# A change to a kernel

A Trainium2 kernel in Tile. Each change is traced through the code before it is run; then its result is given, and at the end why.

## The inputs

From the reference program:

~~~python
D_MODEL = 1024
BATCH = 1
SEQ = 512
DEPTH = 2
CHUNK = 64
D_MIX = D_MODEL
GLA_DV = 96
GLA_DK = 48
GLA_WIDTH = 3 * D_MODEL // 8
GLA_HEADS = GLA_WIDTH // GLA_DV
GLA_KEY_WIDTH = GLA_HEADS * GLA_DK
GLA_GATE_RANK = 16
GLA_GATE_TAU = 16.0
CONV_WIDTH = D_MODEL // 4
CONV_KERNEL = 31
ATT_HEAD_DIM = 64
ATT_WIDTH = 3 * D_MODEL // 8
ATT_HEADS = ATT_WIDTH // ATT_HEAD_DIM
ATT_LEFT_CHUNKS = 8
ATT_BAND_CHUNKS = ATT_LEFT_CHUNKS + 1
ATT_BAND = ATT_BAND_CHUNKS * CHUNK
MAX_REL_DIST = 128
N_REL = 2 * MAX_REL_DIST + 1
D_FF = 4 * D_MODEL
EPS = 1e-6
NEG_INF = -1e30
IN_SIZES = (
    GLA_KEY_WIDTH,
    GLA_KEY_WIDTH,
    GLA_WIDTH,
    GLA_WIDTH,
    GLA_GATE_RANK,
    2 * CONV_WIDTH,
    ATT_WIDTH,
    ATT_WIDTH,
    ATT_WIDTH,
)
D_IN = int(sum(IN_SIZES))
IN_SPLITS = [int(s) for s in np.cumsum(IN_SIZES)[:-1]]
kernel_name = "hybrid_gla_conformer_chunkattn_encoder"
_first_inputs = setup_inputs
_narrow_inputs = setup_inputs
~~~

The reference program's inputs, by name, type and shape:

~~~text
x: float32 [1, 512, 1024]
norm_mix: float32 [2, 1024]
w_in: float32 [2, 1024, 2832]
w_gla_gate: float32 [2, 16, 192]
b_gla_gate: float32 [2, 192]
gla_norm: float32 [2, 384]
w_dw: float32 [2, 31, 256]
b_dw: float32 [2, 256]
conv_ln_g: float32 [2, 256]
conv_ln_b: float32 [2, 256]
rel_bias: float32 [2, 6, 257]
w_out: float32 [2, 1024, 1024]
norm_ffn: float32 [2, 1024]
w_up: float32 [2, 1024, 4096]
w_down: float32 [2, 4096, 1024]
norm_final: float32 [1024]
~~~

## The kernel

This version passes the check below.

~~~python
from contextlib import ExitStack, nullcontext
import concourse.bass as bass
import concourse.tile as tile
from concourse import mybir
from concourse._compat import with_exitstack
F32 = mybir.dt.float32
F32R = mybir.dt.float32r
AF = mybir.ActivationFunctionType
ALU = mybir.AluOpType
AX = mybir.AxisListType
P = 128
DM = 1024
T = 512
NT = T // P
KT = DM // P
DEPTH = 2
CHUNK = 64
NCH = T // CHUNK
GH, GDK, GDV = 4, 48, 96
GP = 64
GTAU = 16.0
CW, CK = 256, 31
AH, AD = 6, 64
FF = 4 * DM
EPS = 1e-6
NEG = -1e30
MAXREL = 128
N_IN, N_UP = 9, 32
OUT_K = ((5, 6, 3, 4), (0, 1, 2, 7))
CHA = 192 + 288
CHB = 96 + 384
CHC = 384
NC3 = 3 * P
PAIRS0 = ((0, "vv"), (2, "pp"), (4, "pp"), (6, "pp"))
PAIRS1 = ((0, "v"), (1, "v"), (2, "pp"), (4, "vv"), (6, "pv"))
GRAIN = 2
SBUFS, RAWBUFS, HIBUFS = 61, 4, 4
PACE = (
    (0, 0, 0.2),
    (0, 0, 0.5),
    (0.25, 0, 0.4),
    (0.15, 0, 0.45),
    (0.3, 0.1, 0.55),
    (0.35, 0.4, 0.4),
    (0.4, 0.6, 0.8),
    (0.3, 0.35),
)
NWARM = 8
C_NM, C_NF, C_DW, C_BD, C_LG, C_LB, NCOL = 0, 8, 16, 78, 80, 82, 84
K_ID, K_TRI, K_IND, K_QS, NK = 0, 128, 256, 258, 259
@with_exitstack
def encoder_kernel(
    ctx: ExitStack,
    tc: tile.TileContext,
    xT: bass.AP,
    wc: bass.AP,
    wo: bass.AP,
    wm: bass.AP,
    wta: bass.AP,
    wtb: bass.AP,
    wtc: bass.AP,
    cols_d: bass.AP,
    wgate: bass.AP,
    gnorm: bass.AP,
    relx: bass.AP,
    nfin: bass.AP,
    consts: bass.AP,
    out: bass.AP,
):
    nc = tc.nc
    cp = ctx.enter_context(tc.tile_pool(name="cp", bufs=1))
    wp = ctx.enter_context(tc.tile_pool(name="wp", bufs=1))
    sp = ctx.enter_context(tc.tile_pool(name="sp", bufs=1))
    pp = ctx.enter_context(tc.tile_pool(name="pp", bufs=1, space=bass.MemoryType.PSUM))
    def s_tile(name, dt=F32):
        return sp.tile([P, T], dt, tag="s", bufs=SBUFS, name=name)
    def small(shape, name):
        return sp.tile(shape, F32, tag="sm", bufs=24, name=name)
    def mm_ps(name):
        return pp.tile([P, T], F32, tag="mm", bufs=3, name=name)
    def aux_ps(name):
        return pp.tile([P, T], F32, tag="aux", bufs=5, name=name)
    hT = [cp.tile([P, T], F32, name=f"hT{k}") for k in range(KT)]
    kc = cp.tile([P, NK], F32, name="kc")
    ones = cp.tile([P, P], F32, name="ones")
    ones_r = cp.tile([P, P], F32R, name="ones_r")
    tri_r = cp.tile([P, P], F32R, name="tri_r")
    nf = cp.tile([P, KT], F32, name="nf")
    eps = cp.tile([P, 1], F32, name="eps")
    ksp = [cp.tile([P, 2, GH, GP], F32, name=f"ksp{i}") for i in range(2)]
    hp = [cp.tile([P, CK - 1 + T], F32, name=f"hp{i}") for i in range(2)]
    ident = kc[:, K_ID : K_ID + P]
    tri = kc[:, K_TRI : K_TRI + P]
    ind = kc[:, K_IND : K_IND + 2]
    qsc = kc[:, K_QS : K_QS + 1]
    ahead = [False]
    def prep(src, n, name):
        raw = wp.tile([P, n], F32, tag="wraw", bufs=RAWBUFS, name=f"r_{name}")
        hi = wp.tile([P, n], F32R, tag="whi", bufs=HIBUFS, name=f"h_{name}")
        lo = wp.tile([P, n], F32R, tag="wlo", bufs=HIBUFS, name=f"l_{name}")
        with tc.high_priority() if ahead[0] else nullcontext():
            nc.sync.dma_start(out=raw, in_=src)
            nc.scalar.copy(out=hi, in_=raw)
            nc.vector.tensor_tensor(out=lo, in0=raw, in1=hi.bitcast(F32), op=ALU.subtract)
        return hi, lo
    def split(full, name):
        hi = s_tile(f"{name}h", F32R)
        lo = s_tile(f"{name}l", F32R)
        nc.scalar.copy(out=hi, in_=full)
        nc.vector.tensor_tensor(out=lo, in0=full, in1=hi.bitcast(F32), op=ALU.subtract)
        return hi, lo
    def spread(ps, w, full, name):
        hi, lo = split(full, name)
        nc.tensor.matmul(out=ps, lhsT=w, rhs=hi, start=True, stop=False)
        nc.tensor.matmul(out=ps, lhsT=w, rhs=lo, start=False, stop=True)
    def scaled_split(kt, gcol, name):
        hi = s_tile(f"{name}h", F32R)
        lo = s_tile(f"{name}l", F32R)
        nc.scalar.activation(out=hi, in_=hT[kt], func=AF.Copy, scale=gcol)
        nc.vector.scalar_tensor_tensor(
            out=lo, in0=hT[kt], scalar=gcol, in1=hi.bitcast(F32), op0=ALU.mult, op1=ALU.subtract
        )
        return hi, lo
    def add_square(kt, ss, name):
        if kt == 0:
            nc.scalar.activation(out=ss, in_=hT[kt], func=AF.Square)
        else:
            sq = s_tile(f"{name}sq")
            nc.scalar.activation(out=sq, in_=hT[kt], func=AF.Square)
            nc.vector.tensor_tensor(out=ss, in0=ss, in1=sq, op=ALU.add)
    def group(ps, w, x, kts, first, last, m=P, cols=slice(0, T)):
        hi, lo = w
        n = len(kts)
        for i, kt in enumerate(kts):
            xh, xl = (a[:, cols] for a in x[kt])
            sl = slice(i * m, (i + 1) * m)
            nc.tensor.matmul(out=ps, lhsT=hi[:, sl], rhs=xh, start=first and i == 0, stop=False)
            nc.tensor.matmul(out=ps, lhsT=hi[:, sl], rhs=xl, start=False, stop=False)
            nc.tensor.matmul(out=ps, lhsT=lo[:, sl], rhs=xh, start=False, stop=last and i == n - 1)
    def col_sums(src, name, w=ones):
        pc = aux_ps(f"{name}pc")
        for j in range(NT):
            nc.tensor.matmul(
                out=pc[:, j : j + 1], lhsT=src[:, j * P : (j + 1) * P], rhs=w[:, 0:1],
                start=True, stop=True,
            )
        return pc[:, 0:NT]
    def rsqrt(n, name, alloc=None, v=None, ps=None, scale=1.0):
        names = ("y", "t", "r") if ps is None else ("y", "t", "r", "v")
        y, t, r, *rest = (
            (alloc(f"{name}{i}") if alloc else small([P, n], f"{name}{i}"))[:, 0:n] for i in names
        )
        if v is None:
            v = rest[0]
            nc.scalar.activation(out=t, in_=ps, func=AF.Ln, scale=scale, bias=eps)
            nc.vector.tensor_scalar(
                out=v, in0=ps, scalar1=scale, scalar2=EPS, op0=ALU.mult, op1=ALU.add
            )
        else:
            nc.scalar.activation(out=t, in_=v, func=AF.Ln)
        nc.scalar.activation(out=y, in_=t, func=AF.Exp, scale=-0.5)
        nc.vector.scalar_tensor_tensor(out=r, in0=y, scalar=-0.5, in1=y, op0=ALU.mult, op1=ALU.mult)
        nc.vector.tensor_tensor(out=r, in0=r, in1=v, op=ALU.mult)
        nc.vector.scalar_tensor_tensor(out=r, in0=r, scalar=1.5, in1=y, op0=ALU.add, op1=ALU.mult)
        return r
    def bcast(c, name):
        dg = s_tile(f"{name}dg")
        for j in range(NT):
            nc.vector.tensor_scalar(
                out=dg[:, j * P : (j + 1) * P], in0=ident, scalar1=c[:, j : j + 1],
                scalar2=None, op0=ALU.mult,
            )
        pb = aux_ps(f"{name}pb")
        nc.tensor.matmul(out=pb, lhsT=ones, rhs=dg, start=True, stop=True)
        return pb
    def bcast_sb(c, name):
        pb = bcast(c, name)
        rb = s_tile(f"{name}rb")
        nc.scalar.copy(out=rb, in_=pb)
        return rb
    def log_sigmoid(z, n, name):
        t = s_tile(f"{name}t")
        nc.scalar.activation(out=t[:, :n], in_=z, func=AF.Abs)
        nc.scalar.activation(out=t[:, :n], in_=t[:, :n], func=AF.Exp, scale=-1.0)
        nc.scalar.activation(out=t[:, :n], in_=t[:, :n], func=AF.Ln, bias=1.0)
        ls = s_tile(f"{name}ls")
        nc.vector.scalar_tensor_tensor(
            out=ls[:, :n], in0=z, scalar=0.0, in1=t[:, :n], op0=ALU.min, op1=ALU.subtract
        )
        return ls
    def sigmoid(z, n, name):
        ls = log_sigmoid(z, n, name)
        nc.scalar.activation(out=ls[:, :n], in_=ls[:, :n], func=AF.Exp)
        return ls
    class Steps:
        def __init__(self, gen):
            self.gen, self.due = gen, 0.0
        def go(self, n):
            self.due += n
            while self.due >= 1.0:
                self.due -= 1.0
                next(self.gen, None)
        def finish(self):
            for _ in self.gen:
                pass
    def products_us(n):
        return n * T * 3 / 2400.0
    nc.scalar.preload_act_table_set("natural_log_exp_and_others")
    nc.vector.memset(ones, 1.0)
    nc.vector.memset(eps, EPS)
    nc.vector.tensor_copy(out=ones_r, in_=ones)
    warm = aux_ps("warm")
    for i in range(NWARM):
        nc.tensor.matmul(out=warm[:, 0:P], lhsT=ones, rhs=ones, start=i == 0, stop=i == NWARM - 1)
    for i in range(2):
        nc.gpsimd.memset(ksp[i], 0.0)
        nc.gpsimd.memset(hp[i][:, 0 : CK - 1], 0.0)
    halves = (slice(0, T // 2), slice(T // 2, T))
    def final_norm(ss, c):
        n = T // 2
        nm_ = f"nf{c.start}"
        sq = s_tile(f"{nm_}sq")
        nc.scalar.activation(out=sq[:, c], in_=hT[KT - 1][:, c], func=AF.Square)
        pb = aux_ps(f"{nm_}pb")
        nc.tensor.matmul(out=pb[:, 0:n], lhsT=ones, rhs=ss[:, c], start=True, stop=False)
        nc.tensor.matmul(out=pb[:, 0:n], lhsT=ones, rhs=sq[:, c], start=False, stop=True)
        return rsqrt(n, nm_, s_tile, ps=pb[:, 0:n], scale=1.0 / DM)
    def final_scale(r, c, pairs):
        n = T // 2
        nm_ = f"nf{c.start}"
        for m0, engines in pairs:
            k = len(engines)
            o = s_tile(f"{nm_}o{m0}")
            for i in range(k):
                m = m0 + i
                oi = o[:, i * n : (i + 1) * n]
                if engines[i] == "p":
                    hn = s_tile(f"{nm_}h{m}")
                    nc.scalar.activation(
                        out=hn[:, 0:n], in_=hT[m][:, c], func=AF.Copy, scale=nf[:, m : m + 1]
                    )
                    nc.gpsimd.tensor_tensor(out=oi, in0=hn[:, 0:n], in1=r, op=ALU.mult)
                else:
                    nc.vector.scalar_tensor_tensor(
                        out=oi, in0=hT[m][:, c], scalar=nf[:, m : m + 1], in1=r,
                        op0=ALU.mult, op1=ALU.mult,
                    )
            nc.sync.dma_start(
                out=out[m0 : m0 + k, :, c].rearrange("m p t -> p m t"),
                in_=o[:, 0 : k * n].rearrange("p (m t) -> p m t", t=n),
            )
    x = [None] * KT
    ss = None
    rf = []
    for l in range(DEPTH):
        cl = cp.tile([P, NCOL], F32, name=f"cl{l}")
        if l > 0:
            nc.sync.dma_start(out=cl, in_=cols_d[l])
        wg = cp.tile([P, GH * GP], F32, name=f"wg{l}")
        gn = cp.tile([P, GH * GDV], F32, name=f"gn{l}")
        if l == 0:
            ss = s_tile("ss0")
        def w_tile(i):
            return prep(wm[l, i], KT * P, f"w{l}_{i}")
        def in_group(i, alloc=mm_ps):
            w = w_tile(i)
            ps = alloc(f"in{l}_{i}")
            group(ps, w, x, range(KT), True, True)
            return ps
        def in_pieces(i, done, alloc=mm_ps):
            w = w_tile(i)
            ps = alloc(f"in{l}_{i}")
            for k in range(0, KT, GRAIN):
                wk = tuple(a[:, k * P : (k + GRAIN) * P] for a in w)
                group(ps, wk, x, range(k, k + GRAIN), k == 0, k + GRAIN == KT)
                if k + GRAIN < KT:
                    yield products_us(GRAIN)
            done(ps)
            yield products_us(GRAIN)
        psb = [mm_ps(f"cv{l}_{c}") for c in range(3)]
        k = 0
        for n in (1, 1, 2, 2, 2):
            if l == 0:
                for i in range(n):
                    nc.sync.dma_start(out=hT[k + i], in_=xT[k + i])
                if k == 0:
                    nc.sync.dma_start(out=cl, in_=cols_d[l])
            w = prep(wc[l, :, k * NC3 : (k + n) * NC3], n * NC3, f"wc{l}_{k}")
            for i in range(n):
                kt = k + i
                if l == 0:
                    x[kt] = scaled_split(kt, cl[:, C_NM + kt : C_NM + kt + 1], f"x0_{kt}")
                    add_square(kt, ss, f"s0_{kt}")
                for c in range(3):
                    wk = tuple(a[:, i * NC3 + c * P : i * NC3 + (c + 1) * P] for a in w)
                    group(psb[c], wk, x[kt : kt + 1], [0], kt == 0, kt == KT - 1)
            k += n
        if l == 0:
            nc.sync.dma_start(out=kc, in_=consts)
            nc.sync.dma_start(out=nf, in_=nfin)
            nc.vector.tensor_copy(out=tri_r, in_=tri)
        nc.sync.dma_start(out=wg, in_=wgate[l])
        nc.sync.dma_start(out=gn, in_=gnorm[l : l + 1, :].broadcast_to([P, GH * GDV]))
        rc = rsqrt(NT, f"n1_{l}", ps=col_sums(ss, f"n1_{l}"), scale=1.0 / DM)
        psb.append(in_group(0, aux_ps))
        ahead[0] = True
        rb = bcast_sb(rc, f"n1_{l}")
        sg = []
        for c in range(2):
            b_s = s_tile(f"cb{l}_{c}")
            nc.vector.tensor_tensor(out=b_s, in0=psb[c], in1=rb, op=ALU.mult)
            sg.append(sigmoid(b_s, T, f"cs{l}_{c}"))
        for c in range(2):
            psa = psb[2 + c]
            a_s = s_tile(f"ca{l}_{c}")
            nc.vector.tensor_tensor(out=a_s, in0=psa, in1=rb, op=ALU.mult)
            nc.vector.tensor_tensor(out=hp[c][:, CK - 1 :], in0=a_s, in1=sg[c], op=ALU.mult)
        mix = [None] * KT
        def conv_steps():
            acc = [s_tile(f"acc{l}_{c}") for c in range(2)]
            def weight(c, j):
                return cl[:, C_DW + c * CK + j : C_DW + c * CK + j + 1]
            def tap(c, j):
                nc.vector.scalar_tensor_tensor(
                    out=acc[c], in0=hp[c][:, j : j + T], scalar=weight(c, j), in1=acc[c],
                    op0=ALU.mult, op1=ALU.add,
                )
            for c in range(2):
                nc.scalar.activation(
                    out=acc[c], in_=hp[c][:, 0:T], func=AF.Identity, scale=weight(c, 0),
                    bias=cl[:, C_BD + c : C_BD + c + 1],
                )
            for j in range(1, CK):
                for c in range(2):
                    tap(c, j)
                yield True
            sm = s_tile(f"lns{l}")
            nc.vector.tensor_tensor(out=sm, in0=acc[0], in1=acc[1], op=ALU.add)
            pm = aux_ps(f"lnm{l}")
            spread(pm, ones_r, sm, f"lnm{l}")
            yield True
            sq = []
            for c in range(2):
                nc.vector.scalar_tensor_tensor(
                    out=acc[c], in0=pm, scalar=-1.0 / CW, in1=acc[c], op0=ALU.mult, op1=ALU.add
                )
                q = s_tile(f"lnq{l}_{c}")
                nc.scalar.activation(out=q, in_=acc[c], func=AF.Square)
                sq.append(q)
            nc.vector.tensor_tensor(out=sq[0], in0=sq[0], in1=sq[1], op=ALU.add)
            yield True
            pv = aux_ps(f"lnp{l}")
            spread(pv, ones_r, sq[0], f"lnv{l}")
            rr = rsqrt(T, f"ln{l}", s_tile, ps=pv, scale=1.0 / CW)
            yield True
            for c in range(2):
                z = acc[c]
                nc.vector.scalar_tensor_tensor(
                    out=z, in0=z, scalar=cl[:, C_LG + c : C_LG + c + 1], in1=rr,
                    op0=ALU.mult, op1=ALU.mult,
                )
                nc.vector.tensor_scalar(
                    out=z, in0=z, scalar1=cl[:, C_LB + c : C_LB + c + 1], scalar2=None, op0=ALU.add
                )
                s = sigmoid(z, T, f"sw{l}_{c}")
                nc.vector.tensor_tensor(out=s, in0=z, in1=s, op=ALU.mult)
                mix[3 + c] = split(s, f"mc{l}_{c}")
                yield True
        conv = Steps(conv_steps())
        v_s, av = [], []
        gates = [None] * NT
        qT = [None, None]
        gmx = []
        def gla_query(i, ps):
            q = s_tile(f"gq{l}_{i}")
            if i == 0:
                nc.gpsimd.memset(q[32:64], 1.0)
                parts = (slice(0, GDK), slice(64, P))
            else:
                parts = (slice(0, P),)
            with tc.high_priority():
                for pr in parts:
                    nc.vector.scalar_tensor_tensor(
                        out=q[pr], in0=ps[pr], scalar=qsc[pr], in1=rb[pr],
                        op0=ALU.mult, op1=ALU.mult,
                    )
            qT[i] = q
        def token_group(wt, n, name, evac):
            ws = [prep(wt[l, i], 2 * n, f"{name}{l}_{i}") for i in range(4)]
            for t in range(NT):
                ps = mm_ps(f"{name}{l}p{t}")
                ts = slice(t * P, (t + 1) * P)
                for kt in range(KT):
                    hi, lo = (a[:, (kt % 2) * n : (kt % 2 + 1) * n] for a in ws[kt // 2])
                    xh, xl = x[kt]
                    nc.tensor.matmul(out=ps[:, :n], lhsT=xh[:, ts], rhs=hi, start=kt == 0, stop=False)
                    nc.tensor.matmul(out=ps[:, :n], lhsT=xh[:, ts], rhs=lo, start=False, stop=False)
                    nc.tensor.matmul(out=ps[:, :n], lhsT=xl[:, ts], rhs=hi, start=False, stop=kt == KT - 1)
                    if kt == KT - 1:
                        evac(t, ps)
                    if (kt + 1) % GRAIN == 0:
                        yield products_us(GRAIN) * n / T
        def scaled(out, in_, t):
            with tc.high_priority():
                nc.scalar.activation(out=out, in_=in_, func=AF.Copy, scale=rc[:, t : t + 1])
        def evac_a(t, ps):
            scaled(
                ksp[t // 2][:, t % 2, :, 0:GDK], ps[:, 0:192].rearrange("p (h d) -> p h d", d=GDK), t
            )
            scaled(v_s[t][:, 0:288], ps[:, 192:480], t)
        def evac_b(t, ps):
            v_s.append(s_tile(f"gv{l}_{t}"))
            av.append(s_tile(f"av{l}_{t}"))
            scaled(v_s[t][:, 288:384], ps[:, 0:96], t)
            scaled(av[t][:, 0:384], ps[:, 96:480], t)
        def evac_c(t, ps):
            g = s_tile(f"gg{l}_{t}")
            scaled(g[:, 0:384], ps[:, 0:384], t)
            s = sigmoid(g[:, 0:384], 384, f"gs{l}_{t}")
            nc.gpsimd.tensor_tensor(out=s[:, 0:384], in0=s[:, 0:384], in1=g[:, 0:384], op=ALU.mult)
            gates[t] = s
        def gla_gates(kd, decs):
            ls = []
            for i in range(2):
                pz = aux_ps(f"gz{l}_{i}")
                for j in range(2):
                    t = 2 * i + j
                    nc.tensor.matmul(
                        out=pz[:, j * 256 : (j + 1) * 256], lhsT=qT[0][:, t * P : (t + 1) * P],
                        rhs=wg, start=True, stop=True,
                    )
                a = log_sigmoid(pz, T, f"gl{l}_{i}")
                px = aux_ps(f"gx{l}_{i}")
                spread(px, tri_r, a, f"gxs{l}_{i}")
                e = s_tile(f"ge{l}_{i}")
                nc.scalar.activation(out=e, in_=px, func=AF.Exp, scale=1.0 / GTAU)
                nc.vector.tensor_tensor(
                    out=e, in0=e, in1=ksp[i].rearrange("p a h d -> p (a h d)"), op=ALU.mult
                )
                kd.append(e)
                ls.append(a)
                yield True
            pe_ = aux_ps(f"gn{l}")
            for t in range(NT):
                if t == 2:
                    yield True
                for pr in range(2):
                    o0 = (t % 2) * 256 + pr * P
                    nc.tensor.matmul(
                        out=pe_[:, pr * NCH + 2 * t : pr * NCH + 2 * t + 2],
                        lhsT=ls[t // 2][:, o0 : o0 + P], rhs=ind, start=True, stop=True,
                    )
            dec = small([P, 2 * NCH], f"dec{l}")
            nc.scalar.activation(out=dec, in_=pe_[:, 0 : 2 * NCH], func=AF.Exp, scale=1.0 / GTAU)
            decs.append(dec)
            yield True
        def gla_states(kd, dec, o_s):
            def chunk_products(i):
                pk = [aux_ps(f"kv{l}_{i}_{h}") for h in range(2)]
                for t in (2 * i, 2 * i + 1):
                    for pr in range(2):
                        for h in range(2):
                            rows = slice(h * CHUNK, (h + 1) * CHUNK)
                            for hh in range(2):
                                hd = 2 * pr + hh
                                o0 = (t % 2) * 256 + hd * GP
                                c0 = (2 * (t % 2) + pr) * GDV
                                nc.tensor.matmul(
                                    out=pk[h][hh * GP : (hh + 1) * GP, c0 : c0 + GDV],
                                    lhsT=kd[i][rows, o0 : o0 + GP],
                                    rhs=v_s[t][rows, hd * GDV : (hd + 1) * GDV],
                                    start=True, stop=True,
                                )
                return pk
            prev = None
            for t in range(NT):
                if t % 2 == 0:
                    kvs = chunk_products(t // 2)
                    yield True
                sts = []
                for h in range(2):
                    n = 2 * t + h
                    pk = kvs[h]
                    c0 = 2 * (t % 2) * GDV
                    cur = sp.tile([P, 2 * GDV], F32, tag="st", bufs=4, name=f"st{l}_{n}")
                    if n == 0:
                        nc.vector.tensor_copy(out=cur, in_=pk[:, 0 : 2 * GDV])
                    else:
                        for pr in range(2):
                            cc = slice(pr * GDV, (pr + 1) * GDV)
                            nc.vector.scalar_tensor_tensor(
                                out=cur[:, cc], in0=prev[:, cc],
                                scalar=dec[:, pr * NCH + n : pr * NCH + n + 1],
                                in1=pk[:, c0 + pr * GDV : c0 + (pr + 1) * GDV],
                                op0=ALU.mult, op1=ALU.add,
                            )
                    prev = cur
                    sts.append(cur)
                o = s_tile(f"os{l}_{t}")
                ov = o[:, 0:384].rearrange("p (a b d) -> p a b d", b=2, d=GDV)
                pos = [aux_ps(f"go{l}_{t}_{hh}") for hh in range(2)]
                for pr in range(2):
                    for hh in range(2):
                        rr = slice(hh * GP, (hh + 1) * GP)
                        for h in range(2):
                            n = 2 * t + h
                            nc.tensor.matmul(
                                out=pos[hh][h * CHUNK : (h + 1) * CHUNK, pr * GDV : (pr + 1) * GDV],
                                lhsT=qT[pr][rr, n * CHUNK : (n + 1) * CHUNK],
                                rhs=sts[h][rr, pr * GDV : (pr + 1) * GDV], start=True, stop=True,
                            )
                for hh in range(2):
                    nc.scalar.copy(
                        out=ov[:, :, hh, :],
                        in_=pos[hh][:, 0 : 2 * GDV].rearrange("p (a d) -> p a d", d=GDV),
                    )
                o_s.append(o)
                yield True
                sq = s_tile(f"oq{l}_{t}")
                nc.scalar.activation(out=sq[:, 0:384], in_=o[:, 0:384], func=AF.Square)
                vs = small([P, GH], f"ov{l}_{t}")
                nc.vector.reduce_sum(
                    out=vs, in_=sq[:, 0:384].rearrange("p (h d) -> p h d", d=GDV), axis=AX.X
                )
                nc.vector.tensor_scalar(
                    out=vs, in0=vs, scalar1=1.0 / GDV, scalar2=EPS, op0=ALU.mult, op1=ALU.add
                )
                r = rsqrt(GH, f"on{l}_{t}", v=vs)
                for g in range(GH):
                    gc = slice(g * GDV, (g + 1) * GDV)
                    nc.vector.scalar_tensor_tensor(
                        out=o[:, gc], in0=o[:, gc], scalar=r[:, g : g + 1], in1=gn[:, gc],
                        op0=ALU.mult, op1=ALU.mult,
                    )
                yield True
        def gla_out(o_s, t):
            o = o_s[t]
            nc.vector.tensor_tensor(
                out=o[:, 0:384], in0=o[:, 0:384], in1=gates[t][:, 0:384], op=ALU.mult
            )
            pt = aux_ps(f"ot{l}_{t}")
            for f in range(3):
                nc.tensor.transpose(
                    out=pt[:, f * P : (f + 1) * P], in_=o[:, f * P : (f + 1) * P], identity=ident
                )
            ts = slice(t * P, (t + 1) * P)
            if t == 0:
                gmx.extend(
                    tuple(s_tile(f"gm{l}_{f}{i}", F32R) for i in range(2)) for f in range(3)
                )
            for f, (hi, lo) in enumerate(gmx):
                src = pt[:, f * P : (f + 1) * P]
                nc.scalar.copy(out=hi[:, ts], in_=src)
                nc.vector.tensor_tensor(
                    out=lo[:, ts], in0=src, in1=hi.bitcast(F32)[:, ts], op=ALU.subtract
                )
        biases = [[] for _ in range(3)]
        def load_bias(pr):
            for s in range(2):
                h = 2 * pr + s
                b = s_tile(f"ab{l}_{h}")
                nc.sync.dma_start(out=b, in_=relx[l, h])
                nc.gpsimd.memset(b[0:CHUNK, T - CHUNK : T], NEG)
                biases[pr].append(b)
        def att_evac(pr, i, ps):
            name = f"{l}_{pr}_{i}"
            s = s_tile(f"aq{name}")
            with tc.high_priority():
                nc.vector.scalar_tensor_tensor(
                    out=s, in0=ps, scalar=AD ** -0.5 if i == 0 else 1.0, in1=rb,
                    op0=ALU.mult, op1=ALU.mult,
                )
            qk[pr].append(split(s, f"qk{name}"))
        def att_pair(pr, qk):
            (qh, ql), (kh, kl) = qk
            pos = []
            bias = biases[pr]
            probs, pts, shared = {}, {}, {}
            def room(kind, i, s):
                key = (kind, "b" if i == 1 else (s, i // 3))
                if key not in shared:
                    shared[key] = s_tile(f"{kind}{l}_{2 * pr + s}_{i}")
                c0 = (0, 2 * P * s, P, 0)[i]
                return shared[key][:, c0 : c0 + (i + 1) * P]
            def scores(idx):
                pss = [aux_ps(f"sc{l}_{2 * pr + s}_{idx[0]}") for s in range(2)]
                for i in idx:
                    nk = max((i + 1) * P, 2 * P)
                    c0 = (i - idx[0]) * nk
                    qc = slice(i * P, (i + 1) * P)
                    for t, (q, k) in enumerate(((qh, kh), (ql, kh), (qh, kl))):
                        for s in range(2):
                            rows = slice(s * AD, (s + 1) * AD)
                            nc.tensor.matmul(
                                out=pss[s][:, c0 : c0 + nk], lhsT=q[rows, qc], rhs=k[rows, 0:nk],
                                start=t == 0, stop=t == 2,
                            )
                for i in idx:
                    for s in range(2):
                        softmax(i, s, pss[s][:, (i - idx[0]) * 2 * P :])
            def softmax(i, s, psc):
                n = (i + 1) * P
                nm_ = f"{l}_{2 * pr + s}_{i}"
                sn = room("sn", i, s)
                mx = small([P, 1], f"mx{nm_}")
                nc.vector.tensor_tensor_reduce(
                    out=sn[:, 0:n], in0=psc[:, 0:n], in1=bias[s][:, T - n : T], scale=-1.0,
                    scalar=3.0e38, op0=ALU.add, op1=ALU.min, accum_out=mx,
                )
                sm = small([P, 1], f"su{nm_}")
                nc.scalar.activation(
                    out=sn[:, 0:n], in_=sn[:, 0:n], func=AF.Exp, scale=-1.0, bias=mx, accum_out=sm
                )
                ri = small([P, 1], f"ri{nm_}")
                nc.vector.reciprocal(out=ri, in_=sm)
                nc.scalar.activation(out=sn[:, 0:n], in_=sn[:, 0:n], func=AF.Copy, scale=ri)
                probs[i, s] = sn
            def turn(i, s):
                n = (i + 1) * P
                nm_ = f"{l}_{2 * pr + s}_{i}"
                sn = probs[i, s]
                pt = aux_ps(f"pt{nm_}")
                for j in range(i + 1):
                    nc.tensor.transpose(
                        out=pt[:, j * P : (j + 1) * P], in_=sn[:, j * P : (j + 1) * P], identity=ident
                    )
                p_ = room("ps", i, s)
                nc.scalar.copy(out=p_[:, 0:n], in_=pt[:, 0:n])
                pts[i, s] = p_
            def values(i):
                for j in range(i + 1):
                    for s in range(2):
                        h = 2 * pr + s
                        nc.tensor.matmul(
                            out=pos[0][s * AD : (s + 1) * AD, i * P : (i + 1) * P],
                            lhsT=av[j][:, h * AD : (h + 1) * AD],
                            rhs=pts[i, s][:, j * P : (j + 1) * P],
                            start=j == 0, stop=j == i,
                        )
            def turns(*idx):
                for i in idx:
                    for s in range(2):
                        turn(i, s)
            def attended(*idx):
                if not pos:
                    pos.append(aux_ps(f"ao{l}_{pr}"))
                for i in idx:
                    values(i)
            for step, *idx in (
                (scores, (0, 1)), (scores, (2,)), (turns, 0, 1), (scores, (3,)), (turns, 2),
                (attended, 0, 1), (turns, 3), (attended, 2, 3),
            ):
                step(*idx)
                yield True
            mix[5 + pr] = split(pos[0], f"ma{l}_{pr}")
        qk = [[] for _ in range(3)]
        o_s = []
        def qk_into(pr):
            load_bias(pr)
            for i in range(2):
                yield from in_pieces(
                    3 + 2 * pr + i, lambda ps: att_evac(pr, i, ps), aux_ps if pr == 0 else mm_ps
                )
        def gla_queries():
            for i in range(2):
                yield from in_pieces(1 + i, lambda ps: gla_query(i, ps))
        def att_steps():
            for pr in range(3):
                yield from att_pair(pr, qk[pr])
        def gla_steps():
            kd, decs = [], []
            yield from gla_gates(kd, decs)
            yield from gla_states(kd, decs[0], o_s)
            for t in range(NT):
                gla_out(o_s, t)
                yield True
            for f in range(3):
                mix[f] = gmx[f]
        x2 = [None] * KT
        ss = s_tile(f"ss2_{l}")
        def out_proj(part):
            n = KT // 2
            for m in range(KT):
                if m % 2 == 0:
                    w2 = prep(wo[l, part, m // 2], 2 * n * P, f"wo{l}_{part}_{m}")
                w = tuple(a[:, (m % 2) * n * P : (m % 2 + 1) * n * P] for a in w2)
                ps = mm_ps(f"op{l}_{part}_{m}")
                for i in range(0, n, GRAIN):
                    wk = tuple(a[:, i * P : (i + GRAIN) * P] for a in w)
                    group(ps, wk, mix, OUT_K[part][i : i + GRAIN], i == 0, i + GRAIN == n)
                    if i + GRAIN < n:
                        yield products_us(GRAIN)
                with tc.high_priority():
                    nc.vector.tensor_tensor(out=hT[m], in0=hT[m], in1=ps, op=ALU.add)
                if part == 1:
                    x2[m] = scaled_split(m, cl[:, C_NF + m : C_NF + m + 1], f"x2{l}_{m}")
                    add_square(m, ss, f"s2{l}_{m}")
                yield products_us(GRAIN)
        att, gla = Steps(att_steps()), Steps(gla_steps())
        for units, rates in (
            (qk_into(0), PACE[0]),
            (token_group(wtb, CHB, "tb", evac_b), PACE[1]),
            (qk_into(1), PACE[2]),
            (gla_queries(), PACE[3]),
            (token_group(wta, CHA, "ta", evac_a), PACE[4]),
            (qk_into(2), PACE[5]),
            (token_group(wtc, CHC, "tc", evac_c), PACE[6]),
        ):
            for us in units:
                for s, n in zip((att, gla, conv), rates):
                    s.go(n * us)
        conv.finish()
        for us in out_proj(0):
            for s, n in zip((att, gla), PACE[7]):
                s.go(n * us)
        att.finish()
        gla.finish()
        for r in out_proj(1):
            pass
        r2b = None
        ssn = s_tile(f"ss1_{l + 1}")
        xn = [None] * KT
        last = l == DEPTH - 1
        if not last:
            cln = cp.tile([P, KT], F32, name=f"cln{l}")
            nc.sync.dma_start(out=cln, in_=cols_d[l + 1, :, C_NM : C_NM + KT])
        for half in range(2):
            hh = []
            for i in range(N_UP // 2):
                f = half * (N_UP // 2) + i
                w = w_tile(N_IN + f)
                ps = mm_ps(f"up{l}_{f}")
                group(ps, w, x2, range(KT), True, True)
                if half == 0 and i == 0:
                    pv = aux_ps(f"n2p{l}")
                    spread(pv, ones_r, ss, f"n2s{l}")
                    v, y, r2b = (s_tile(f"n2{i}{l}") for i in ("v", "y", "r"))
                    nc.vector.tensor_scalar(
                        out=v, in0=pv, scalar1=1.0 / DM, scalar2=EPS, op0=ALU.mult, op1=ALU.add
                    )
                    nc.scalar.activation(out=y, in_=pv, func=AF.Ln, scale=1.0 / DM, bias=eps)
                    nc.scalar.activation(out=y, in_=y, func=AF.Exp, scale=-1.0)
                    nc.vector.scalar_tensor_tensor(
                        out=r2b, in0=v, scalar=-1.0, in1=y, op0=ALU.mult, op1=ALU.mult
                    )
                    nc.vector.scalar_tensor_tensor(
                        out=r2b, in0=r2b, scalar=2.0, in1=y, op0=ALU.add, op1=ALU.mult
                    )
                r = s_tile(f"ur{l}_{f}")
                nc.scalar.activation(out=r, in_=ps, func=AF.Relu)
                nc.scalar.activation(out=r, in_=r, func=AF.Square)
                hi = s_tile(f"uh{l}_{f}", F32R)
                lo = s_tile(f"ul{l}_{f}", F32R)
                nc.vector.tensor_copy(out=hi, in_=r)
                nc.vector.tensor_tensor(out=lo, in0=r, in1=hi.bitcast(F32), op=ALU.subtract)
                hh.append((hi, lo))
            for m in range(KT):
                ws = [w_tile(N_IN + N_UP + m * 4 + half * 2 + q) for q in range(2)]
                ends = last and half == 1 and m == KT - 1
                for c in halves if ends else (slice(0, T),):
                    ps = mm_ps(f"dn{l}_{half}_{m}_{c.start}")
                    for q in range(2):
                        group(ps[:, c], ws[q], hh[q * KT : (q + 1) * KT], range(KT), q == 0, q == 1, cols=c)
                    t = s_tile(f"dt{l}_{half}_{m}_{c.start}")
                    nc.vector.tensor_tensor(out=t[:, c], in0=ps[:, c], in1=r2b[:, c], op=ALU.mult)
                    nc.vector.tensor_tensor(out=hT[m][:, c], in0=hT[m][:, c], in1=t[:, c], op=ALU.add)
                    if ends:
                        rf.append((final_norm(ssn, c), c))
                        if c.start == 0:
                            final_scale(*rf[0], PAIRS0)
                if half == 1 and not ends:
                    add_square(m, ssn, f"s1{l + 1}_{m}")
                    if not last:
                        xn[m] = scaled_split(m, cln[:, m : m + 1], f"x{l + 1}_{m}")
        x, ss = xn, ssn
    final_scale(*rf[1], PAIRS1)
def _layout(a):
    import numpy as np
    f = np.float32
    def arr(n):
        return np.asarray(a[n])
    def tall(w):
        return w.reshape(-1, P, w.shape[1]).transpose(1, 0, 2).reshape(P, -1)
    def pad_heads(w):
        o = np.zeros(w.shape[:-1] + (GH, GP), f)
        o[..., :GDK] = w.reshape(w.shape[:-1] + (GH, GDK))
        return o.reshape(w.shape[:-1] + (GH * GP,))
    w_in, w_out, w_up, w_down = arr("w_in"), arr("w_out"), arr("w_up"), arr("w_down")
    gq, gk, gv, gg, glr, cu, aq, ak, av = 0, 192, 384, 768, 1152, 1168, 1680, 2064, 2448
    wm = np.empty((DEPTH, N_IN + 2 * N_UP, P, KT * P), f)
    wo = np.empty((DEPTH, 2, KT // 2, P, KT * P), f)
    wc = np.empty((DEPTH, P, KT * NC3), f)
    wta = np.empty((DEPTH, 4, P, 2 * CHA), f)
    wtb = np.empty((DEPTH, 4, P, 2 * CHB), f)
    wtc = np.empty((DEPTH, 4, P, 2 * CHC), f)
    cols = np.empty((DEPTH, P, NCOL), f)
    wgate = np.zeros((DEPTH, P, GH * GP), f)
    wgl, bgl = arr("w_gla_gate"), arr("b_gla_gate")
    for l in range(DEPTH):
        w = w_in[l]
        qp = pad_heads(w[:, gq : gq + 192])
        qa = qp[:, 0:P].copy()
        qa[:, 112:128] = w[:, glr : glr + 16]
        c3 = np.concatenate([w[:, cu + o : cu + o + P] for o in (256, 384, 0)], axis=1)
        wc[l] = c3.reshape(KT, P, NC3).transpose(1, 0, 2).reshape(P, KT * NC3)
        tiles = [w[:, cu + P : cu + 2 * P], qa, qp[:, P : 2 * P]]
        for p in range(AH // 2):
            tiles += [w[:, aq + p * P : aq + (p + 1) * P], w[:, ak + p * P : ak + (p + 1) * P]]
        w6 = w_out[l].reshape(KT, P, KT // 2, 2, P)
        for part, ks in enumerate(OUT_K):
            wo[l, part] = w6[list(ks)].transpose(2, 1, 3, 0, 4).reshape(KT // 2, P, KT * P)
        tiles += [w_up[l][:, m * P : (m + 1) * P] for m in range(N_UP)]
        tiles += [
            w_down[l][q * DM : (q + 1) * DM, m * P : (m + 1) * P] for m in range(KT) for q in range(4)
        ]
        for i, t in enumerate(tiles):
            wm[l, i] = tall(t)
        def wide(c):
            return c.reshape(4, 2, P, c.shape[1]).transpose(0, 2, 1, 3).reshape(4, P, -1)
        wta[l] = wide(np.concatenate([w[:, gk : gk + 192], w[:, gv : gv + 288]], axis=1))
        wtb[l] = wide(np.concatenate([w[:, gv + 288 : gv + 384], w[:, av : av + 384]], axis=1))
        wtc[l] = wide(w[:, gg : gg + 384])
        cols[l, :, C_NM : C_NM + 8] = arr("norm_mix")[l].reshape(8, P).T
        cols[l, :, C_NF : C_NF + 8] = arr("norm_ffn")[l].reshape(8, P).T
        cols[l, :, C_DW : C_DW + 62] = (
            arr("w_dw")[l].reshape(CK, 2, P).transpose(2, 1, 0).reshape(P, 2 * CK)
        )
        for c, n in ((C_BD, "b_dw"), (C_LG, "conv_ln_g"), (C_LB, "conv_ln_b")):
            cols[l, :, c : c + 2] = arr(n)[l].reshape(2, P).T
        wgate[l, 112:128] = pad_heads(wgl[l])
        wgate[l, GDK] = pad_heads(bgl[l])
    dist = np.arange(P)[:, None] + (T - P) - np.arange(T)[None, :]
    relx = arr("rel_bias")[:, :, np.clip(dist, -MAXREL, MAXREL) + MAXREL]
    i = np.arange(P)
    consts = np.zeros((P, NK), f)
    consts[:, K_ID : K_ID + P] = i[:, None] == i[None, :]
    consts[:, K_TRI : K_TRI + P] = (i[:, None] > i[None, :]) & (
        i[:, None] // CHUNK == i[None, :] // CHUNK
    )
    consts[:, K_IND : K_IND + 2] = i[:, None] // CHUNK == np.arange(2)[None, :]
    consts[:, K_QS] = np.where(i < 112, GDK ** -0.5, 1.0)
    return {
        "xT": np.ascontiguousarray(arr("x")[0].T).reshape(KT, P, T),
        "wc": wc,
        "wo": wo,
        "wm": wm,
        "wta": wta,
        "wtb": wtb,
        "wtc": wtc,
        "cols": cols,
        "wgate": wgate,
        "gnorm": arr("gla_norm"),
        "relx": np.ascontiguousarray(relx),
        "nfin": np.ascontiguousarray(arr("norm_final").reshape(8, P).T),
        "consts": consts,
    }
def kernel(**inputs):
    import numpy as np
    import concourse.bacc as bacc
    from concourse.bass_utils import run_bass_kernel_spmd
    nc = bacc.Bacc("TRN2", target_bir_lowering=False, num_devices=1)
    arrays, args = {}, []
    for name, a in _layout(inputs).items():
        a = np.ascontiguousarray(a)
        arrays[f"in_{name}"] = a
        args.append(
            nc.dram_tensor(f"in_{name}", a.shape, mybir.dt.from_np(a.dtype), kind="ExternalInput").ap()
        )
    o = nc.dram_tensor("out_y", (KT, P, T), F32, kind="ExternalOutput").ap()
    with tile.TileContext(nc) as tc:
        encoder_kernel(tc, *args, o)
    r = run_bass_kernel_spmd(nc, [arrays], core_ids=[0])
    y = np.asarray(r.results[0]["out_y"]).reshape(DM, T)
    return np.ascontiguousarray(y.T)[None]
~~~

## The check

Each version is built for the chip and then run in the instruction-level simulator with its race detector on. The run must end, and the outputs must be finite and agree with the reference within bounds. A version can fail by a data race, a semaphore race, a deadlock, NaN or inf, wrong values, a read of memory that it has not written, or a refusal by the build. The simulator fills memory that was never written with NaN and refuses most reads of bytes that still belong to an earlier tile. Tile gives a tile its slot at its first write; tiles of one tag take their slots in the order in which the code first writes them, while other ready work may be reordered; a deadlock over slots is found when the kernel is built.

## Change 1, to the kernel above

~~~diff
--- before.py
+++ after.py
@@ -34,7 +34,7 @@
 PAIRS0 = ((0, "vv"), (2, "pp"), (4, "pp"), (6, "pp"))
 PAIRS1 = ((0, "v"), (1, "v"), (2, "pp"), (4, "vv"), (6, "pv"))
 GRAIN = 2
-SBUFS, RAWBUFS, HIBUFS = 61, 4, 4
+SBUFS, RAWBUFS, HIBUFS = 65, 2, 4
 PACE = (
     (0, 0, 0.2),
     (0, 0, 0.5),
~~~

### Trace

1. The diff has one hunk and one line: `SBUFS, RAWBUFS, HIBUFS = 61, 4, 4` becomes `65, 2, 4`. Tag "s" (`[P, T]` F32 or F32R) gains four slots, and tag "wraw" drops from four slots to two. Tags "whi" and "wlo" stay at four. No shape, index, PSUM tag or instruction changes.

2. Space: do four more "s" slots fit? A slot is 512 x 4 = 2048 B, so the growth is 8192 B. A raw slot takes the largest n sent to `prep`. `w_tile` passes 1024, `wc` at most 2 x 384 = 768, the token groups at most 2 x 480 = 960, and `out_proj` 2 x 4 x 128 = 1024. The slot is therefore 4096 B and two fewer free 8192 B. The net change is zero.

3. The total in bytes, as the margin may be thin. s is 65 x 2048 = 133120; raw 8192; hi plus lo 32768: 174080. From cp: hT 16384, kc 1036, the three 512 B squares 1536, nf 32, eps 4, ksp 4096, hp 4336, cl 672, wg 2048, gn 3072, cln 32: 33248. sm is 24 x 64 = 1536 (`dec` is the widest at 16 columns) and st 4 x 768 = 3072. The sum is 211936 B. The Trainium skill's SBUF page gives about 208 KiB usable, 212992 B. About 1 KiB is left, and rounding the few odd tiles to 32 B costs about 100 B. The old constants give the same sum.

4. Do two raw slots starve a caller that needs several at once? The worst is `ws = [prep(wt[l, i], 2 * n, ...) for i in range(4)]`. First trip: raw0 is written by `nc.sync.dma_start(out=raw, in_=src)`, read by `nc.scalar.copy(out=hi, in_=raw)` and by the subtract into `lo`. Raw1 takes the second slot. Raw2 needs raw0's two readers, which come earlier in the code and need only hi0 and lo0. Raw3 needs raw1's readers likewise. `prep` returns `hi, lo` and never raw, so no later line holds a raw slot.

5. Could hi and raw together close a circle? Suppose the four hi slots are held by a token group and raw4, raw5 are filled ahead for the next unit. Their copies wait for hi0 and lo0. Those are freed by the group's matmuls, which read hi, lo and x and wait on no raw later than raw3. After the last `t = 3` trip the slots free and raw4 drains. With `ahead[0]` true, priority can pull the DMA early, but first writes within a tag stay in code order, so raw6 cannot pass raw5. At the earliest unfinished instruction, every held slot belongs to an earlier tile of its tag, and raw's live count in code order is one.

6. The FFN middle trip: `ws = [w_tile(...) for q in range(2)]` holds two hi and two lo; raw for q = 0 frees before q = 1 needs more than the second slot. The last pair, with `ends` true, uses the same `ws` for both column halves and keeps no raw. Nothing waits on itself.

7. Reuse hazard: may the DMA for raw2 overwrite raw0 while ScalarE or VectorE still reads? Both reads are recorded accesses of the tile `raw`, so the slot's release depends on both, on two engines. The DMA gets its waits from that release. Plain DMA order is not relied on; the copy waits for the full completion of its own load.

8. The four new "s" slots start as never-written memory. Is some "s" tile read outside its written part? `gla_query` i = 0 writes 32:64 by memset, then 0:48 and 64:128, covering all 128 rows. `v_s` gets 288:384 in `evac_b` and 0:288 in `evac_a`, and only 0:384 is read. `gmx` is filled per `ts` for all four t before `mix[f] = gmx[f]`. `room` packs i = 0 at 0 with i = 2 at 128, and i = 1 at 0 and 256, each written by the softmax or copy before its read. `final_norm` reads only `sq[:, c]`. A fresh slot exposes no unwritten byte.

9. More "s" slots only loosen the live count: a code order that fits 61 fits 65. Timing shifts, since loads run at most two ahead and more activations may be in flight, but the data edges and the PSUM tags (3 + 5 banks) stay as they were.

10. Weighing: the riskiest new access is the DMA into a raw slot two preps after its last use. It is closed by the `lo` subtract inside `prep`, the last reader, which precedes the next first write. Space is exactly balanced. The forecast is a pass, with slower weight prefetch as the likely cost.

Verdict before the run: it passes the check (chance of passing: 95 in 100).

### Result

The version passed the check.

## Why change 1 passed

A near version deadlocked:

~~~text
DeadlockException: Deadlock detected!
Tile h_tb0_2_460 (needed by I-463, InstTensorCopy from kernel.py::103) is waiting for a slot of tag 'whi' of pool 'wp' (bufs=2); all of that tag's slots are held by h_tb0_0_448, h_tb0_1_454.
Tile r_w0_5_611 (needed by I-614, InstDMACopy from kernel.py::102) is waiting for a slot of tag 'wraw' of pool 'wp' (bufs=2); all of that tag's slots are held by r_tb0_2_459, r_tb0_3_465.
Tile tb0p3_572 (needed by I-573, InstMatmult from kernel.py::396) is waiting for a slot of tag 'mm' of pool 'pp' (bufs=3); all of that tag's slots are held by tb0p0_471, tb0p1_504, tb0p2_537.
[cut]
~~~

From that version to this one:

~~~diff
--- before.py
+++ after.py
@@ -35,5 +35,5 @@
 PAIRS1 = ((0, "v"), (1, "v"), (2, "pp"), (4, "vv"), (6, "pv"))
 GRAIN = 2
-SBUFS, RAWBUFS, HIBUFS = 73, 2, 2
+SBUFS, RAWBUFS, HIBUFS = 65, 2, 4
 PACE = (
     (0, 0, 0.2),
~~~

The tightest place is `ws = [prep(wt[l, i], 2 * n, f"{name}{l}_{i}") for i in range(4)]` in `token_group`. Every `t` walks `kt` 0 to 7 through all four pairs, so four hi and four lo tiles are live together until the last `t`. `HIBUFS` at 4 holds exactly that.

Raw needs less. `prep` returns only `hi, lo`, and the subtract into `lo` is raw's last reader, so a raw tile dies inside its own `prep`; two slots only shorten the prefetch. The two raw slots removed pay for the four "s" slots: 8192 B each way.

The near version differs only in 73 for `SBUFS` and 2 for `HIBUFS`. Its message shows `h_tb0_2_460` waiting on 'whi', held by `h_tb0_0_448` and `h_tb0_1_454`. Their last readers are the `t = 3` matmuls into `tb0p3_572`, which waits for an 'mm' slot held by `tb0p0_471`, `tb0p1_504` and `tb0p2_537`; those three products cannot finish without the third pair. The 'wraw' wait is downstream: `r_tb0_2_459` and `r_tb0_3_465` cannot be consumed without hi slots. The 'mm' wait is a link of the circle itself, since it holds back the last readers of the two held hi tiles.

The rule comes from the code and the message: a tag with fewer slots than its tiles live at once in code order deadlocks when the last readers of the held tiles wait, themselves or through another tag, for the tile that lacks a slot. The near version's two raw slots also stand in the passing one, protected there by four hi slots.

On a chip. No chip run of this version is shown, and a pass in the simulator leaves that open.

The trace in hindsight. Steps 4 and 5 decided it: raw dies inside `prep`, and "the four hi slots are held by a token group" without any dependence on a later raw tile. Recounted, step 3's 211936 B holds, with about 900 B to about 212,800 B, and padding to 32 B adds 96 B. The pass settles the doubts over raw starvation and space in the build. Step 10's "slower weight prefetch" is a guess about time that this check does not measure.

To carry over. When pool slot counts are traded, count for each tag the tiles that all its callers together keep live: a staging tile that dies inside its helper can lose slots down to the prefetch depth, while here, with three 'mm' slots, the tiles that the list of four returns need four.
